# A change to a kernel

A Trainium2 kernel in raw Bass. Each change is traced through the code before it is run; then its result is given, and at the end why.

## The inputs

From the reference program:

~~~python
D_MODEL = 1024
BATCH = 1
SEQ = 1024
DEPTH = 2
DEC_BATCH = 8
DEC_SEQ = 4
PAST_LEN = 256
PAGE_SIZE = 128
N_A_LAYERS = DEPTH // 2
N_B_LAYERS = DEPTH - N_A_LAYERS
D_RNN = D_MODEL
N_LRU_BLOCKS = 8
LRU_BLOCK = D_RNN // N_LRU_BLOCKS
LRU_C = 8.0
CONV_A_WIDTH = 4
N_HEADS = 16
HEAD_DIM = D_MODEL // N_HEADS
D_FF = 3 * D_MODEL
CONV_F_WIDTH = 3
Q_BLOCK = 128
FORGET_BIAS_OFFSET = 3.0
RMS_EPS = 1e-6
kernel_name = "yoco_hawk_fox_convffn_step"
~~~

The reference program's inputs, by name, type and shape:

~~~text
x_prompt: float32 [1, 1024, 1024]
x_sample: float32 [8, 4, 1024]
cache_k: float32 [20, 128, 16, 64]
cache_v: float32 [20, 128, 16, 64]
cache_logf: float32 [20, 128, 16]
state_lru_h: float32 [1, 8, 1024]
state_lru_conv: float32 [1, 8, 3, 1024]
state_ffn_conv: float32 [2, 8, 2, 3072]
page_table: int32 [8, 2]
norm_a_g: float32 [1, 1024]
w_a_in: float32 [1, 1024, 2048]
conv_a_w: float32 [1, 4, 1024]
conv_a_b: float32 [1, 1024]
w_a_gate: float32 [1, 8, 128, 256]
b_a_gate: float32 [1, 8, 256]
lru_lambda: float32 [1, 1024]
w_a_out: float32 [1, 1024, 1024]
norm_f_g: float32 [2, 1024]
w_f_in: float32 [2, 1024, 6144]
conv_f_w: float32 [2, 3, 3072]
conv_f_b: float32 [2, 3072]
w_f_out: float32 [2, 3072, 1024]
norm_kv_g: float32 [1024]
w_kv: float32 [1024, 2064]
b_forget: float32 [16]
norm_b_g: float32 [1, 1024]
w_q: float32 [1, 1024, 1024]
w_o: float32 [1, 1024, 1024]
norm_out_g: float32 [1024]
~~~

## The kernel

This version passes the check below. Parts that the changes do not touch are left out, as marked.

~~~python
from contextlib import ExitStack
import numpy as np
import concourse.bass as bass
from concourse import mybir
F32 = mybir.dt.float32
F32R = mybir.dt.float32r
BF16 = mybir.dt.bfloat16
I32 = mybir.dt.int32
ALU = mybir.AluOpType
ACT = mybir.ActivationFunctionType
P = 128
D = 1024
KT = D // P
SEQ = 1024
DB, DS = 8, 4
NS = DB * DS
T = SEQ + NS
CH = T // 3
TAIL = SEQ - 2 * CH
NH, HD = 16, 64
NHP = NH // 2
PAST, PAGE = 256, 128
NPG = PAST // PAGE
# ... lines 24 to 27 left out
NQB = SEQ // P
# ... lines 29 to 34 left out
B_CONSTS = 6 + DB * NPG
# ... lines 36 to 43 left out
J_O = J_QKV + 3 * NHP
# ... lines 45 to 51 left out
PVS = 1 + NQB
def hybrid_step_kernel(nc, ins, outs):
    ctx = ExitStack()
    with ctx:
        base = (nc.sbuf_base + 31) // 32 * 32
        end = [base]
        def at(name, shape, dt, offset):
            return nc.alloc_sbuf_tensor_at(name, shape, dt, offset=offset)
# ... lines 60 to 64 left out
        def sem(name):
            return ctx.enter_context(nc.semaphore(name))
        o_x7 = end[0] + 4 * (KT - 1) * T
        X = at("X", [P, KT, T], F32, region(KT * T))
        o_x = region(2 * KT * T)
        end_x = o_x + 8 * KT * T
        XH = at("XH", [P, KT, T], F32R, o_x)
        XL = at("XL", [P, KT, T], F32R, o_x + 4 * KT * T)
# ... lines 73 to 79 left out
        RS = at("RS", [P, T], F32, region(T))
# ... lines 81 to 84 left out
        ident = at("ident", [P, P], F32, region(P))
        cvec = at("cvec", [P, 2], F32, region(8))
        ptab = at("ptab", [1, DB * NPG], I32, region(16))
# ... lines 88 to 93 left out
        RW = SEQ + WA - 1 + DB * (DS + WA - 1)
# ... lines 95 to 101 left out
        XCH = at("XCH", [P, T], F32R, o); o += 4 * T
# ... lines 103 to 107 left out
        SQ = [GR[:, 0, :], GR[:, 1, :], GI[:, 0, :], GI[:, 1, :], TM[:, 0, :], TM[:, 1, :], U[:, 0, :], U[:, 1, :]]
        aS = at("aS", [P, KT, DB, DS + 1], F32, o_c)
        bS = at("bS", [P, KT, DB, DS + 1], F32, o_c + 4 * 320)
        apar = at("apar", [P, KT, 8], F32, o_s)
        clam = at("clam", [P, KT, 2], F32, o_s + 4 * 64)
        cst = at("cst", [P, KT, DB, WA - 1], F32, o_s + 4 * 80)
        cop = at("cop", [P, KT, WA - 1], F32, o_s + 4 * 272)
        cos = at("cos", [P, KT, DB, WA - 1], F32, o_s + 4 * 296)
        hl = at("hl", [P, KT, 1 + DB], F32, o_c + 4 * 640)
        FYH = at("FYH", [P, FT, T], F32R, o_y)
        FYL = at("FYL", [P, FT, T], F32R, o_y + 4 * FT * T)
        GW = SEQ + WF - 1 + DB * (DS + WF - 1)
# ... lines 120 to 125 left out
        fst = at("fst", [P, FT, DB, WF - 1], F32, o_s + 4 * 24)
        fop = at("fop", [P, FT, WF - 1], F32, o_s + 4 * 120)
        fos = at("fos", [P, FT, DB, WF - 1], F32, o_s + 4 * 136)
# ... lines 129 to 131 left out
        QHL, KHH, KLL = [], [], []
        for h in range(2):
            QHL.append(at(f"QHL{h}", [P, SEQ], F32R, o)); o += 4 * SEQ
            KHH.append(at(f"KHH{h}", [P, SEQ], F32R, o)); o += 4 * SEQ
        KLL.append(at("KLL0", [P, SEQ], F32R, o)); o += 4 * SEQ
        KLL.append(at("KLL1", [P, SEQ], F32R, o_x7))
        KLL1_last = at("KLL1_last", [P, SEQ], F32R, o_y)
        NF_last = at("NF_last", [P, SEQ], F32, o_y + 4 * T)
        YO = at("YO", [P, KT, 2, T], F32R, o_y)
        YOH, YOL = YO[:, :, 0, :], YO[:, :, 1, :]
        VV = at("VV", [P, NQB, 4, HD], F32R, o); o += 8 * SEQ
        SB = at("SB", [P, 2, SEQ], F32, o); o += 8 * SEQ
        o_p = o
        PTH = [at("PTH", [P, NQB, 2, P], F32R, o_p), at("PTH_odd", [P, NQB // 2, 2, P], F32R, o_u)]
        PTL = [at("PTL", [P, NQB, 2, P], F32R, o_p + 8 * SEQ),
               at("PTL_odd", [P, NQB // 2, 2, P], F32R, o_u + 4 * SEQ)]
        VS = at("VS", [P, T], F32, o_p + 12 * SEQ)
        o += 12 * SEQ + 4 * T
        NF = at("NF", [P, SEQ], F32, o); o += 4 * SEQ
        DFc = at("DFc", [P, DK], F32, o); o += 4 * DK
        SEL = at("SEL", [P, 2 * NS], F32, o); o += 8 * NS
        QD = at("QD", [P, DB, 2, DS], F32, o); o += 8 * NS
        assert o <= end_y
        CC = at("CC", [P, DB, PAST], F32, o_u)
        QXd = at("QXd", [P, DB, DB * 2 * DS + 2 * DS], F32, o_c)
# ... lines 157 to 163 stand in the diff
        LP = at("LP", [P, NPG, DB, NH], F32, o_p + 12 * DK)
        LNX = at("LNX", [NS, DB, NH], F32, o_p + 12 * DK + 4 * 256)
        ON16 = at("ON16", [NH, SEQ], F32, o_p + 12 * DK + 4 * 384)
        maskF = at("maskF", [P, P], F32, o_p + 8 * SEQ + 4 * 512)
        o_t = o_c + 4 * 864
        nmax = at("nmax", [P, UNITS], F32, o_t)
        lsum = at("lsum", [P, UNITS], F32, o_t + 4 * 32)
        linv = at("linv", [P, UNITS], F32, o_t + 4 * 64)
        bfg = at("bfg", [NH, 1], F32, o_t + 4 * 96)
        identB = at("identB", [P, P], BF16, o_t + 4 * 128)
        maskB = at("maskB", [P, P], BF16, o_t + 4 * 192)
        psum = ctx.enter_context(nc.psum_tensor("psum", [P, 8, 512], F32))
        def acc(slot):
            return psum[:, 3 * slot:3 * slot + 3, 0:CH]
        S_ps = psum[:, 0:2, :].rearrange("p a b -> p (a b)")
        O_ps = psum[:, 2, :]
        T_alt = psum[:, 3:5, :].rearrange("p a b -> p (a b)")
        T_ps = psum[:, 6:8, :].rearrange("p a b -> p (a b)")
        HALF = [slice(0, HD), slice(HD, P)]
        def t_unit(c, v):
            return T_alt if c == NHP - 1 and v % 2 else T_ps
        def v_place(c):
            return T_alt if c == NHP - 1 else T_ps
        def pt_buf(bufs, c, d):
            return bufs[d % 2 if c == NHP - 1 else 0]
        def pt_unit(bufs, c, v):
            return pt_buf(bufs, c, (v - 1) // 2)[:, 0:UNIT_OF[v][1] + 1, v % 2, :]
        def t_blocks(c, v):
            i = UNIT_OF[v][1]
# ... lines 193 to 198 stand in the diff
        gain_ld, ones_ld, const_ld, gw_ld = sem("gain_ld"), sem("ones_ld"), sem("const_ld"), sem("gw_ld")
        x_ld = [sem(f"x_ld{n}") for n in range(KT)]
        raw_ld = [sem("raw_ld0"), sem("raw_ld1")]
        w_gained, w_hi, w_ready = sem("w_gained"), sem("w_hi"), sem("w_ready")
        job_done, acc_read = sem("job_done"), sem("acc_read")
        x_hi, x_lo, sq_done, sq_sum = sem("x_hi"), sem("x_lo"), sem("sq_done"), sem("sq_sum")
        ms_done, sqrt_done, rstd_ready = sem("ms_done"), sem("sqrt_done"), sem("rstd_ready")
        gw_hi, gw_lo, lam_step = sem("gw_hi"), sem("gw_lo"), sem("lam_step")
        a_pad, a_win, a_rows, a_conv = sem("a_pad"), sem("a_win"), sem("a_rows"), sem("a_conv")
        xc_done, xc_hi, xc_lo = sem("xc_done"), sem("xc_hi"), sem("xc_lo")
        gate_mm, gate_rd = sem("gate_mm"), sem("gate_rd")
        tanh_done, a0_done, m_done, mm2_done = sem("tanh_done"), sem("a0_done"), sem("m_done"), sem("mm2_done")
        a_done, root_done, ix_done, b_done = sem("a_done"), sem("root_done"), sem("ix_done"), sem("b_done")
        scan_done, hs_done, h_dec = sem("scan_done"), sem("hs_done"), sem("h_dec")
        sq_acc, root_ready, rc_ready, rs_t = sem("sq_acc"), sem("root_ready"), sem("rc_ready"), sem("rs_t")
        col_done = sem("col_done")
        rs_act, rs_dve, x_free = sem("rs_act"), sem("rs_dve"), sem("x_free")
        br_gelu, y_done, y_hi, y_lo = sem("br_gelu"), sem("y_done"), sem("y_hi"), sem("y_lo")
        a_out = sem("a_out")
        f_pad, f_par, f_win, f_rows = sem("f_pad"), sem("f_par"), sem("f_win"), sem("f_rows")
        f_c1, f_c2, f_c3, f_gelu = sem("f_c1"), sem("f_c2"), sem("f_c3"), sem("f_gelu")
        h_done, h_hi, h_lo, f_out = sem("h_done"), sem("h_hi"), sem("h_lo"), sem("f_out")
        b_const, fg_one, fg_step, fg_act = sem("b_const"), sem("fg_one"), sem("fg_step"), sem("fg_act")
        lf_ready, lf_out, nf_out = sem("lf_ready"), sem("lf_out"), sem("nf_out")
        lnt, lnx, df_mm, df_rd, qx_zero = sem("lnt"), sem("lnx"), sem("df_mm"), sem("df_rd"), sem("qx_zero")
        nf_ld, sel_ld, mask_ready = sem("nf_ld"), sem("sel_ld"), sem("mask_ready")
        logits_seen, probs_seen = sem("logits_seen"), sem("probs_seen")
        cc_ld = [sem(f"cc_ld{b}") for b in range(DB)]
        q_hi, q_lo, k_hi, k_lo, qd_done = sem("q_hi"), sem("q_lo"), sem("k_hi"), sem("k_lo"), sem("qd_done")
# ... lines 228 to 233 stand in the diff
        yo_done, y_out = sem("yo_done"), sem("y_out")
        y_mm, y_evicted, y_squared, y_summed = sem("y_mm"), sem("y_evicted"), sem("y_squared"), sem("y_summed")
        y_col, y_root, y_rcol, y_rs = sem("y_col"), sem("y_root"), sem("y_rcol"), sem("y_rs")
        def wait(eng, s, v):
            if not isinstance(v, int) or v > 0:
                eng.wait_ge(s, v)
        def wait_apart(eng, s, v, seen):
            eng.wait_ge(s, v)
            if not isinstance(v, int):
                eng.sem_inc(seen, 1)
        def fixed(first, per, step):
            return (first + per * step, 0, 0) if isinstance(step, int) else (first, per, step)
        def shape_of(J):
            for f in (J_F0, J_F1):
                if f <= J < f + FSTEPS * FJ:
                    return (KT * P if (J - f) % FJ < 2 * FT else FT * P), False
            if J == J_FG:
                return KT * NH, True
            return KT * P, J_QKV <= J < J_O
        def load_weights(sp, src, first, per=0, step=0):
            first, per, step = fixed(first, per, step)
            J, par, (n, _) = first + per * step, first % 2, shape_of(first)
            wait(sp, w_ready, J - 1)
            sp.dma_start(WR[:, par, 0:n], src).then_inc(raw_ld[par], 16)
        def hi_weights(act, first, per=0, step=0):
# ... lines 259 to 267 left out
            nc.scalar.activation(WH[:, par, 0:n], WR[:, par, 0:n], ACT.Copy).then_inc(w_hi, 1)
# ... lines 269 to 276 left out
        def k_step(k, slot, wslot, xh, xl, nk, m=P):
            wh = WH[:, wslot, k * m:(k + 1) * m]
            wl = WL[:, wslot, k * m:(k + 1) * m]
            for w, x, part in ((wh, xh, 0), (wh, xl, 1), (wl, xh, 2)):
                for c in range(3):
                    mm = nc.tensor.matmul(psum[0:m, 3 * slot + c, 0:CH], w, x[:, k, c * CH:(c + 1) * CH],
                                          start=(k == 0 and part == 0), stop=(k == nk - 1 and part == 2),
                                          skip_group_check=True)
            return mm
        def job(pe, first, per, step, xh, xl, nk=KT, before_k=None, after_k=None, m=P, freed=None):
# ... lines 287 to 289 left out
            for k in range(nk):
                if before_k:
                    before_k(k)
                mm = k_step(k, par, par, xh, xl, nk, m)
                if k == nk - 1:
                    mm.then_inc(job_done, 1)
                elif freed is not None:
                    mm.then_inc(freed, 1)
# ... lines 298 to 301 left out
        def split_hi(act, p, d, ready, value, gain=None, split=True):
            act.wait_ge(ready, value)
            if split and gain is None:
                nc.scalar.activation(XH[:, d, :], X[:, d, :], ACT.Copy).then_inc(x_hi, 1)
            elif split:
                nc.scalar.activation(XH[:, d, :], X[:, d, :], ACT.Identity,
# ... lines 308 to 310 left out
            nc.scalar.activation(square_to(d), X[:, d, :], ACT.Square).then_inc(sq_done, 1)
        def split_lo(dve, p, d, gain=None):
            dve.wait_ge(x_hi, KT * p + d + 1)
            if gain is None:
                ins_ = nc.vector.tensor_tensor(XL[:, d, :], X[:, d, :], XH[:, d, :].bitcast(F32), ALU.subtract)
            else:
                ins_ = nc.vector.scalar_tensor_tensor(XL[:, d, :], X[:, d, :], gains[:, gain, d:d + 1],
# ... lines 318 to 347 left out
        def windows(x, start, rows):
            return x[:, start:start + DB * rows].rearrange("p (b r) -> p b r", r=rows)
        def scaled_in(dve, slot, buf, pad, rows):
# ... lines 351 to 355 left out
            return nc.vector.tensor_tensor(
                windows(buf, pad + SEQ, rows)[:, :, pad:rows],
                psum[:, 3 * slot + 2, TAIL:CH].rearrange("p (b r) -> p b r", r=DS),
                RS[:, SEQ:T].rearrange("p (b r) -> p b r", r=DS), ALU.mult)
# ... lines 360 to 363 left out
        def _(sp):
            for n in range(KT):
                sp.dma_start(X[:, n, :], ins["xT"][n]).then_inc(x_ld[n], 16)
# ... lines 367 to 371 left out
            sp.dma_start(ident[:, :], ins["ident"]).then_inc(ones_ld, 16)
# ... lines 373 to 380 left out
            for n in range(KT):
                sp.wait_ge(y_lo, n + 1)
                sp.dma_start(X[:, n, :], ins["xT"][n]).then_inc(x_ld[n], 16)
# ... lines 384 to 418 left out
            page = [sp.value_load(ptab[0:1, j:j + 1], min_val=0, max_val=ins["clf"].shape[0] - 1)
                    for j in range(DB * NPG)]
            for b in range(DB):
                for g in range(NPG):
                    sp.dma_start(LP[:, g, b, :], ins["clf"][page[NPG * b + g]]).then_inc(b_const, 16)
            sp.wait_ge(sq_sum, 7 * 2)
            def load_cache(name, hp):
                for b in range(DB):
                    for g in range(NPG):
                        sp.dma_start(CC[:, b, g * PAGE:(g + 1) * PAGE],
                                     ins[name][page[NPG * b + g], hp]).then_inc(cc_ld[b], 16)
# ... lines 430 to 439 left out
            def keys_twice(c, t, h):
                kll = KLL1_last if c == NHP - 1 and h == 1 else KLL[h]
                sp.wait_ge(k_hi, 2 * c + 1 + h + 4 * t)
                sp.dma_start(KHH[h][HALF[1 - h], :].bitcast(F32), KHH[h][HALF[h], :].bitcast(F32)
                             ).then_inc(kh_dup, 16)
                sp.wait_ge(k_lo, 2 * c + 1 + h + 4 * t)
                sp.dma_start(kll[HALF[1 - h], :].bitcast(F32), kll[HALF[h], :].bitcast(F32)
                             ).then_inc(kl_dup, 16)
            def pair(c, t):
                hp, u0, last = c + 2 * t, UNITS * c + 2 * UNITS * t, c == NHP - 1
# ... lines 450 to 459 left out
                if not last:
                    sp.dma_start(SEL[:, :], ins["sel"][hp + 1]).then_inc(sel_ld, 16)
                    load_weights(sp, ins["wqkv"][hp + 1, 2], J_QKV + 3 * c + 5, 6, t)
                    sp.wait_ge(pv_done, PVS * c + 1 + 2 * PVS * t)
                    load_cache("ck", hp + 1)
                keys_twice(c, t, 1)
                if last:
                    sp.wait_ge(k_out, 16 * NHP)
# ... lines 468 to 471 left out
                if c == NHP - 2:
# ... lines 473 to 487 left out
            for c, (a, b) in enumerate(YCHUNKS):
                for d in range(0, KT, 2):
                    sp.wait_ge(yo_done, KT * c + d + 2)
                    sp.dma_start(outs["y"][d:d + 2, :, a:b].rearrange("d p t -> p d t"),
                                 X[:, d:d + 2, a:b]).then_inc(y_out, 16)
            sp.wait_ge(y_out, 16 * len(YCHUNKS) * KT // 2)
            sp.wait_ge(f_out, 64 * FSTEPS)
            sp.wait_ge(k_out, 16 * NHP)
            sp.wait_ge(v_out, 16 * NHP)
            sp.wait_ge(lf_out, 16)
        @block.gpsimd
        def _(pool):
# ... lines 500 to 503 left out
            def conv_rows(n):
                wait(pool, xc_done, 2 * (n - 1))
                nc.gpsimd.tensor_copy(windows(RB[:, n % 2, :], WA - 1 + SEQ, DS + WA - 1)[:, :, 0:WA - 1],
# ... lines 507 to 509 left out
            for n in range(KT):
                pool.wait_ge(acc_read, rec_job(n) + 1)
                nc.gpsimd.tensor_copy(cop[:, n, :], RB[:, n % 2, SEQ:SEQ + WA - 1]).then_inc(a_rows, 1)
                nc.gpsimd.tensor_copy(cos[:, n, :, :],
                                      windows(RB[:, n % 2, :], WA - 1 + SEQ, DS + WA - 1)[:, :, DS:]
                                      ).then_inc(a_rows, 1)
                if n + 2 < KT:
                    conv_rows(n + 2)
            sum_squares(pool, 1)
            pool.wait_ge(job_done, J_F0)
            nc.gpsimd.memset(GB[:, 0:WF - 1], 0.0).then_inc(f_pad, 1)
            def gain(first, per=0, t=0):
                par, (n, _) = first % 2, shape_of(first)
                w = WR[:, par, 0:n].rearrange("p (k m) -> p k m", k=KT)
                g = gains[:, 3 if first >= J_QKV and (first - J_QKV) % 3 == 0 else 2, :]
                pool.wait_ge(raw_ld[par], 16 * (first // 2 + 1 + per // 2 * t))
                nc.gpsimd.tensor_tensor(w, w, g.unsqueeze(2).to_broadcast([P, KT, n // KT]),
                                        ALU.mult).then_inc(w_gained, 1)
            for d in range(1, KT):
                if d >= KT - 2:
                    gain(J_FG + d - (KT - 2))
                add_square(pool, 2, d)
            gain(J_QKV + 1)
            nc.gpsimd.memset(ON16[:, :], 1.0).then_inc(fg_one, 1)
            pool.wait_ge(b_const, 16 * B_CONSTS)
            pool.wait_ge(ones_ld, 48)
            nc.gpsimd.tensor_copy(identB[:, :], ident[:, :]).then_inc(mask_ready, 1)
            nc.gpsimd.tensor_copy(maskB[:, :], maskF[:, :]).then_inc(mask_ready, 1)
# ... lines 538 to 543 stand in the diff
            over_pairs(pool, pair)
            sum_squares(pool, 3)
            pool.wait_ge(job_done, J_F1)
            nc.gpsimd.memset(GB[:, 0:WF - 1], 0.0).then_inc(f_pad, 1)
        @block.scalar
        def _(act):
            act.wait_ge(a_pad, 1)
            nc.scalar.activation(rcol[:, 9:10], rcol[:, 10:11], ACT.Sqrt).then_inc(root_ready, 1)
            act.wait_ge(gain_ld, 16)
            for d in range(KT):
                act.wait_ge(x_ld[d], 16)
                nc.scalar.activation(YH[:, d, :], X[:, d, :], ACT.Identity,
                                     scale=gains[:, 0, d:d + 1]).then_inc(x_hi, 1)
                nc.scalar.activation(SQ[d], X[:, d, :], ACT.Square).then_inc(sq_done, 1)
                if d < 2:
                    hi_weights(act, d)
            act.wait_ge(gw_ld, 16)
            nc.scalar.activation(GWH[:, :, :], GWR[:, :, :], ACT.Copy).then_inc(gw_hi, 1)
            act.wait_ge(ones_ld, 48)
            for func, n in ((ACT.Exp, 1), (ACT.Ln, 2)):
                act.wait_ge(lam_step, n)
                nc.scalar.activation(clam[:, :, 0], clam[:, :, 0], func,
                                     bias=(0.0 if func == ACT.Exp else cvec[:, 1:2])).then_inc(lam_step, 1)
            nc.scalar.activation(rcol[:, 11:12], rcol[:, 10:11], ACT.Sqrt).then_inc(root_ready, 1)
            act.wait_ge(col_done, 1)
# ... lines 569 to 572 left out
            nc.scalar.activation(RS[:, 512:SEQ], psum[:, 6, :], ACT.Copy).then_inc(rs_act, 1)
            def conv_hi(n):
                act.wait_ge(xc_done, 2 * (n + 1))
                wait(act, gate_mm, 3 * n)
                nc.scalar.activation(XCH[:, :], XC[:, n % 2, 0:T], ACT.Copy).then_inc(xc_hi, 1)
# ... lines 578 to 593 left out
            def coefficients(n, weights=None):
# ... lines 595 to 601 left out
                nc.scalar.activation(aS[:, n, :, 1:], TM[:, n % 2, SEQ:T].rearrange("p (b r) -> p b r", r=DS),
# ... lines 603 to 608 left out
            def y_split_hi(n):
# ... lines 610 to 614 left out
                nc.scalar.activation(YH[:, n, :], X[:, n, :], ACT.Copy).then_inc(y_hi, 1)
# ... lines 616 to 654 left out
            def conv_rows(f):
                nc.scalar.activation(windows(GB[:, :], WF - 1 + SEQ, DS + WF - 1)[:, :, 0:WF - 1],
                                     fst[:, f, :, :], ACT.Copy).then_inc(f_win, 1)
            def ffn(L, step, last):
# ... lines 659 to 661 left out
                for j in range(FJ):
# ... lines 663 to 665 left out
                    if j < 2 * FT and j % 2 == 0:
# ... lines 667 to 671 left out
                        nc.scalar.activation(fop[:, f, :], GB[:, SEQ:SEQ + WF - 1], ACT.Copy).then_inc(f_rows, 1)
                        nc.scalar.activation(fos[:, f, :, :],
                                             windows(GB[:, :], WF - 1 + SEQ, DS + WF - 1)[:, :, DS:],
                                             ACT.Copy).then_inc(f_rows, 1)
                        if f + 1 < FT:
                            conv_rows(f + 1)
                    elif j < 2 * FT:
                        act.wait_ge(h_done, F + 1)
                        nc.scalar.activation(FYH[:, f, :], U[:, f % 2, :], ACT.Copy).then_inc(h_hi, 1)
# ... lines 681 to 700 left out
            def queries_hi(c, t, h):
# ... lines 702 to 704 left out
                nc.scalar.activation(QHL[h][HALF[h], :], QS[HALF[h], 0:SEQ], ACT.Copy).then_inc(q_hi, 1)
            def keys_hi(c, t, h):
# ... lines 707 to 710 left out
                nc.scalar.activation(KHH[h][HALF[h], :], KS[HALF[h], 0:SEQ], ACT.Copy).then_inc(k_hi, 1)
            def values_hi(c, t):
                wait(act, pv_done, PVS * c + 2 * PVS * t)
                act.wait_ge(v_t, 1 + 2 * c + 4 * t)
                nc.scalar.activation(VV[:, :, 1:3, :],
                                     v_place(c)[:, 0:SEQ].rearrange("p (a h d) -> p a h d", h=2, d=HD),
                                     ACT.Copy).then_inc(v_hi, 1)
                act.wait_ge(v_t, 2 + 2 * c + 4 * t)
                nc.scalar.activation(VN[:, :], O_ps[0:NS, 0:P], ACT.Copy).then_inc(vn_rd, 1)
            def pair(c, t):
                hp, u0 = c + 2 * t, UNITS * c + 2 * UNITS * t
                def jq(r):
                    return J_QKV + 3 * c + r, 6, t
                if c == 0:
                    queries_hi(0, 0, 0)
                    keys_hi(0, 0, 0)
                for v in range(UNITS + 3):
                    if v == 2:
                        queries_hi(c, t, 1)
                    if v == 3:
                        keys_hi(c, t, 1)
                    if v == Q_SLOT and c < NHP - 1:
                        queries_hi(c + 1, t, 0)
                    if v == K_SLOT and c < NHP - 1:
                        keys_hi(c + 1, t, 0)
                    if v < UNITS:
                        rows, n = (2 * NS, DK) if v == 0 else (P, P * (UNIT_OF[v][1] + 1))
                        act.wait_ge(s_read, u0 + v + 1)
                        nc.scalar.activation(SB[0:rows, v % 2, 0:n], SB[0:rows, v % 2, 0:n], ACT.Exp,
                                             bias=nmax[0:rows, v:v + 1], scale=-1.0,
                                             accum_out=lsum[0:rows, v:v + 1]).then_inc(e_done, 1)
                    if v == 0:
                        values_hi(c, t)
# ... lines 744 to 761 stand in the diff
                    elif v >= 5 and v % 2:
                        d = (v - 5) // 2
                        h = UNIT_OF[2 * d + 2][0]
                        act.wait_ge(pv_done, PVS * c + d + 2 + 2 * PVS * t)
                        nc.scalar.activation(out_double(d, hp), o_double(d)[HALF[1 - h], :],
                                             ACT.Copy).then_inc(o_half, 1)
                    if v in SPLIT_SLOTS and c < NHP - 1:
                        hi_weights(act, *jq(4 + SPLIT_SLOTS.index(v)))
                    if c == NHP - 1 and v == UNITS - 1:
                        act.wait_ge(qk_done, UNITS * NHP)
                        act.wait_ge(k_out, 16 * NHP)
                        o_split_hi(0)
                    if c == NHP - 1 and v == UNITS:
                        o_split_hi(1)
            def o_split_hi(d):
                nc.scalar.activation(YO[:, d, 0, :], X[:, d, :], ACT.Copy).then_inc(o_hi, 1)
            over_pairs(act, pair)
            o_split_hi(2)
            act.wait_ge(pv_done, PVS * NHP)
            act.wait_ge(v_out, 16 * NHP)
            for d in range(3, KT - 1):
                o_split_hi(d)
            act.wait_ge(o_half, PVS * NHP)
            act.wait_ge(o_read, NQB * NHP)
            o_split_hi(KT - 1)
# ... lines 787 to 802 left out
            for c, (a, b) in enumerate(YCHUNKS):
                act.wait_ge(y_evicted, c + 1)
                act.wait_ge(sq_sum, 7 * 3 + 5)
                nc.scalar.activation(U[:, 1, a:b], X[:, KT - 1, a:b], ACT.Square).then_inc(y_squared, 1)
# ... lines 807 to 811 left out
        def _(pe):
            def stream_ready(p):
                return lambda k: pe.wait_ge(x_lo, KT * p + k + 1)
            def gate_chunk(n, c):
# ... lines 816 to 822 left out
                cols = slice(c * CH, (c + 1) * CH)
                for g in range(2):
                    wh, wl = GWH[:, n, g * P:(g + 1) * P], GWL[:, n, g * P:(g + 1) * P]
                    nc.tensor.matmul(psum[:, 6 + g, 0:CH], wh, XCH[:, cols], start=True, stop=False)
                    nc.tensor.matmul(psum[:, 6 + g, 0:CH], wh, XCL[:, cols], start=False, stop=False)
                    mm = nc.tensor.matmul(psum[:, 6 + g, 0:CH], wl, XCH[:, cols], start=False, stop=True)
                mm.then_inc(gate_mm, 1)
# ... lines 830 to 838 left out
            for i in range(9):
                m = min(P, T - P * i)
                mm = nc.tensor.matmul(psum[0:m, 6, i:i + 1], SQ[0][:, P * i:P * i + m], ones[:, 0:1],
                                      start=(i == 0), stop=(i == 8), skip_group_check=True)
            mm.then_inc(col_done, 1)
            k_step(KT - 1, 0, 0, YH, YL, KT).then_inc(job_done, 1)
            pe.wait_ge(rc_ready, 1)
            for i in range(8):
                mm = nc.tensor.transpose(psum[:, 7 - i // 4, P * (i % 4):P * (i % 4 + 1)],
                                         rcol[:, i:i + 1].to_broadcast([P, P]), ident[:, :])
                if i % 4 == 3:
                    mm.then_inc(rs_t, 1)
            nc.tensor.transpose(psum[:, 2, CH:CH + NS], rcol[0:NS, 8:9].to_broadcast([NS, P]),
                                ident[0:NS, 0:NS]).then_inc(rs_t, 1)
# ... lines 853 to 895 left out
            nc.tensor.transpose(psum[0:NS, 7, 0:NH], VS[0:NH, SEQ:T], ident[0:NH, 0:NH]).then_inc(lnt, 1)
# ... lines 897 to 904 left out
            nc.tensor.matmul(S_ps[:, 0:DK], LNX[:, :, :].rearrange("p b h -> p (b h)"), CN[:, :],
                             start=False, stop=True).then_inc(df_mm, 1)
            def pair(c, t):
                u0, last = UNITS * c + 2 * UNITS * t, c == NHP - 1
                steps = [] if last else [(r, k) for r in range(3) for k in range(KT)]
                def project():
# ... lines 911 to 917 left out
                    mm = k_step(k, 1, first % 2, XH, XL, KT)
                    if k == KT - 1:
                        mm.then_inc(job_done, 1)
                def values():
                    pe.wait_ge(acc_read, J_QKV + 3 * c + 3 + 6 * t)
                    wait(pe, pt_lo, (UNITS - 1) * (c + 2 * t))
                    for kb in range(NQB):
                        mm = nc.tensor.transpose(v_place(c)[:, P * kb:P * (kb + 1)], VS[:, P * kb:P * (kb + 1)],
                                                 ident[:, :])
                    mm.then_inc(v_t, 1)
                    wait(pe, o_half, PVS * c + 2 * PVS * t)
                    wait(pe, o_read, NQB * c + 2 * NQB * t)
                    nc.tensor.transpose(O_ps[0:NS, 0:P], VS[:, SEQ:T], ident[:, :]).then_inc(v_t, 1)
                def logits(v):
                    if v > 0 or c > 0:
                        pe.wait_ge(s_read, u0 + v)
                    if v == 0:
# ... lines 935 to 939 left out
                        for b in range(DB):
                            pe.wait_ge(cc_ld[b], 32 * (2 * c + 1) + 128 * t)
                            nc.tensor.matmul(S_ps[0:2 * NS, 0:PAST], QX[:, b, :], CC[:, b, :],
# ... lines 943 to 954 left out
                    q, n = slice(P * i, P * (i + 1)), P * (i + 1)
# ... lines 956 to 961 left out
                    nc.tensor.matmul(S_ps[:, n - P:n], identB[:, :], maskB[:, :], start=False, stop=True,
                                     skip_group_check=True).then_inc(qk_done, 1)
                def turn(v):
                    to = t_unit(c, v)
                    if v == (1 if last else 0):
                        pe.wait_ge(v_lo, c + 1 + 2 * t)
                    if v == 0:
                        wait_apart(pe, p_norm, u0 + v + 1, probs_seen)
                        for g in range(2):
                            nc.tensor.transpose(to[:, 2 * NS * g:2 * NS * (g + 1)],
                                                SB[0:2 * NS, 0, PAGE * g:PAGE * (g + 1)],
                                                ident[0:2 * NS, 0:2 * NS])
                        nc.tensor.transpose(to[0:NS, 4 * NS:6 * NS], SB[0:2 * NS, 0, PAST:DK],
                                            ident[0:2 * NS, 0:2 * NS]).then_inc(t_done, 1)
                        return
                    other = v - 2 if last else v - 1
                    if other == 0:
                        pe.wait_ge(pt_hi, u0 + 1)
                    elif other > 0:
                        pe.wait_ge(pt_lo, (UNITS - 1) * c + other + 2 * (UNITS - 1) * t)
                    pe.wait_ge(p_norm, u0 + v + 1)
                    for kb in range(UNIT_OF[v][1] + 1):
                        mm = nc.tensor.transpose(to[:, P * kb:P * (kb + 1)],
                                                 SB[:, v % 2, P * kb:P * (kb + 1)], ident[:, :])
                    mm.then_inc(t_done, 1)
# ... lines 987 to 1003 stand in the diff
                    pe.wait_ge(pt_lo, (UNITS - 1) * c + v + 2 * (UNITS - 1) * t)
                    if d == 0:
                        pe.wait_ge(o_half, PVS * c + 1 + 2 * PVS * t)
                    wait(pe, o_read, NQB * c + d + 2 * NQB * t if c or d else 0)
                    for kb in range(i + 2):
                        b = 0 if kb <= i else 1
                        vv = VV[:, kb, 2 * h:2 * h + 2, :].rearrange("p a d -> p (a d)")
                        for y, part in ((pt_buf(PTH, c, d), 0), (pt_buf(PTL, c, d), 1)):
                            mm = nc.tensor.matmul(o_double(d)[:, P * b:2 * P], vv,
                                                  y[:, kb, b:2, :].rearrange("p a q -> p (a q)"),
                                                  start=(kb == 0 and part == 0), stop=(kb == i + 1 and part == 1),
                                                  skip_group_check=True)
                    mm.then_inc(pv_done, 1)
                if last:
                    logits(0)
                    values()
                    logits(1)
                    for v in range(1, UNITS + 2):
                        if v + 1 < UNITS:
                            logits(v + 1)
                        if v == 2:
# ... lines 1025 to 1030 stand in the diff
                            pe.wait_ge(pt_lo, (UNITS - 1) * NHP - 1)
                            o_k_step(0)
                        if v >= 4 and v % 2 == 0:
                            product((v - 4) // 2)
                    return
                for v in range(UNITS + 2):
                    if v < UNITS:
                        logits(v)
                    if v == 0:
                        values()
                    for _ in range(KSTEPS[v]):
                        project()
                    if v == 2:
                        decode_product()
                    elif v >= 4 and v % 2 == 0:
# ... lines 1046 to 1051 stand in the diff
            over_pairs(pe, pair)
            for k in range(1, KT):
                mm = o_k_step(k)
            mm.then_inc(job_done, 1)
            for d in range(1, KT):
                job(pe, J_O + d, 0, 0, YOH, YOL)
            ffn_layer(1)
            J, par = J_END - 1, (J_END - 1) % 2
            def y_columns(c):
                pe.wait_ge(y_summed, c + 1)
                a, b = YCHUNKS[c]
                tiles = range(a // P, (b + P - 1) // P)
                for i in tiles:
                    m = min(P, b - P * i)
                    mm = nc.tensor.matmul(psum[0:m, 6 + c % 2, i:i + 1], RS[:, P * i:P * i + m], ones[:, 0:1],
                                          start=(i == tiles[0]), stop=(i == tiles[-1]), skip_group_check=True)
                mm.then_inc(y_col, 1)
            def y_spread(c):
                pe.wait_ge(y_rcol, c + 1)
                a, b = YCHUNKS[c]
                for i in range(a // P, (b + P - 1) // P):
                    m = min(P, b - P * i)
                    mm = nc.tensor.transpose(psum[:, 3 * (1 - par) + c, P * i - a:P * i - a + m],
                                             rcol[0:m, i:i + 1].to_broadcast([m, P]), ident[0:m, 0:m])
                mm.then_inc(y_rs, 1)
            pe.wait_ge(w_ready, J + 1)
            pe.wait_ge(acc_read, J - 1)
            for c, (a, b) in enumerate(YCHUNKS):
                for k in range(FT):
                    wh, wl = WH[:, par, k * P:(k + 1) * P], WL[:, par, k * P:(k + 1) * P]
                    for w, h, part in ((wh, FYH, 0), (wh, FYL, 1), (wl, FYH, 2)):
                        mm = nc.tensor.matmul(psum[:, 3 * par + c, 0:b - a], w, h[:, k, a:b],
                                              start=(k == 0 and part == 0), stop=(k == FT - 1 and part == 2),
                                              skip_group_check=True)
                    if k == FT - 1:
                        mm.then_inc(y_mm, 1)
# ... lines 1088 to 1095 left out
        def _(dve):
            for d in range(KT):
                dve.wait_ge(x_hi, d + 1)
                nc.vector.scalar_tensor_tensor(YL[:, d, :], X[:, d, :], gains[:, 0, d:d + 1],
# ... lines 1100 to 1127 left out
            def rec_in(n):
# ... lines 1129 to 1132 left out
                scaled_in(dve, J % 2, RB[:, b, :], WA - 1, DS + WA - 1).then_inc(acc_read, 1)
                lo_weights(dve, J + 2)
            def conv(n):
# ... lines 1136 to 1152 left out
                nc.vector.scalar_tensor_tensor(
                    XC[:, b, SEQ:T].rearrange("p (b r) -> p b r", r=DS),
                    windows(RB[:, b, :], SEQ + 3, DS + 3)[:, :, 0:DS], apar[:, n, 0:1],
                    windows(XC[:, b, :], SEQ + 3, DS + 3)[:, :, 0:DS],
# ... lines 1157 to 1179 left out
            def state(n):
# ... lines 1181 to 1184 left out
                nc.vector.tensor_tensor(bS[:, n, :, 1:], GI[:, b, SEQ:T].rearrange("p (b r) -> p b r", r=DS),
                                        GR[:, b, SEQ:T].rearrange("p (b r) -> p b r", r=DS), ALU.mult).then_inc(b_done, 1)
                dve.wait_ge(a_done, 2 * (n + 1))
                dve.wait_ge(b_done, 2 * (n + 1))
                nc.vector.tensor_tensor_scan(X[:, n, 0:SEQ], TM[:, b, 0:SEQ], GI[:, b, 0:SEQ], 0.0,
# ... lines 1190 to 1193 left out
                nc.vector.tensor_copy(hl[:, n, 0:1], X[:, n, SEQ - 1:SEQ]).then_inc(h_dec, 1)
                dve.wait_ge(hs_done, n + 1)
                nc.vector.tensor_copy(hl[:, n, 1:], bS[:, n, :, DS]).then_inc(h_dec, 1)
            def branch_y(n):
# ... lines 1198 to 1200 left out
                nc.vector.tensor_tensor(X[:, n, 0:SEQ], U[:, b, 0:SEQ], X[:, n, 0:SEQ], ALU.mult).then_inc(y_done, 1)
                nc.vector.tensor_tensor(X[:, n, SEQ:T].rearrange("p (b r) -> p b r", r=DS),
                                        U[:, b, SEQ:T].rearrange("p (b r) -> p b r", r=DS),
                                        bS[:, n, :, 1:], ALU.mult).then_inc(y_done, 1)
            def y_split_lo(n):
                dve.wait_ge(y_hi, n + 1)
                nc.vector.tensor_tensor(YL[:, n, :], X[:, n, :], YH[:, n, :].bitcast(F32),
# ... lines 1208 to 1245 left out
            for d in range(KT):
# ... lines 1247 to 1249 left out
                nc.vector.tensor_tensor(thirds(X[:, d, :]), acc(J % 2), thirds(X[:, d, :]),
# ... lines 1251 to 1254 left out
            def ffn(L, step, last):
# ... lines 1256 to 1265 left out
                for j in range(FJ - (last and L == 1)):
# ... lines 1267 to 1269 left out
                    if j < 2 * FT and j % 2 == 0:
                        wait(dve, f_rows, 2 * F)
                        scaled_in(dve, slot, GB, WF - 1, DS + WF - 1).then_inc(acc_read, 1)
# ... lines 1273 to 1287 left out
                        nc.vector.scalar_tensor_tensor(
                            CB[:, c, SEQ:T].rearrange("p (b r) -> p b r", r=DS),
                            windows(GB[:, :], SEQ + 2, DS + 2)[:, :, 0:DS], fpar[:, f, 0:1],
                            windows(CB[:, c, :], SEQ + 2, DS + 2)[:, :, 0:DS],
# ... lines 1292 to 1302 left out
                    else:
                        d = j - 2 * FT
                        nc.vector.tensor_tensor(thirds(X[:, d, :]), acc(slot), thirds(X[:, d, :]),
# ... lines 1306 to 1349 left out
            nc.vector.tensor_copy(LNX[:, :, :], psum[0:NS, 7, 0:NH].unsqueeze(1).to_broadcast([NS, DB, NH])
# ... lines 1351 to 1358 left out
            dve.wait_ge(df_mm, 1)
# ... lines 1360 to 1362 left out
            def decode_queries(c, t):
                wait(dve, qk_done, UNITS * (c - 1) + 1 + 2 * UNITS * t if c else 0)
                for h in range(2):
                    q = QS[HALF[h], SEQ:T].rearrange("p (b j) -> p b j", j=DS)
                    nc.vector.tensor_copy(QXd[HALF[h], :, DS * h:DS * (h + 1)], q).then_inc(qd_done, 1)
                    nc.vector.tensor_copy(QD[HALF[h], :, h, :], q).then_inc(qd_done, 1)
            def queries_lo(c, t, h):
                dve.wait_ge(q_hi, 2 * c + 1 + h + 4 * t)
                nc.vector.tensor_tensor(QHL[h][HALF[1 - h], :], QS[HALF[h], 0:SEQ],
                                        QHL[h][HALF[h], :].bitcast(F32), ALU.subtract).then_inc(q_lo, 1)
            def keys_lo(c, t, h):
# ... lines 1374 to 1376 left out
                if c == NHP - 1 and h == 1:
                    dve.wait_ge(q_lo, 2 * NHP)
                    dve.wait_ge(qd_done, 4 * NHP)
                kll = KLL1_last if c == NHP - 1 and h == 1 else KLL[h]
                nc.vector.tensor_tensor(kll[HALF[h], :], KS[HALF[h], 0:SEQ],
                                        KHH[h][HALF[h], :].bitcast(F32), ALU.subtract).then_inc(k_lo, 1)
# ... lines 1383 to 1387 left out
            def add_halves(c, t, d):
                h = UNIT_OF[2 * d + 2][0]
                x = out_double(d, c + 2 * t)
                dve.wait_ge(o_half, PVS * c + d + 2 + 2 * PVS * t)
                nc.vector.tensor_tensor(x, o_double(d)[HALF[h], :], x, ALU.add).then_inc(o_read, 1)
            def pair(c, t):
# ... lines 1394 to 1401 left out
                def maximum(v):
                    rows, n = (2 * NS, DK) if v == 0 else (P, P * (UNIT_OF[v][1] + 1))
                    bias = DM if v == 0 else NF_last if c == NHP - 1 and v > NQB else NF
# ... lines 1405 to 1418 left out
                def probs_lo(v):
                    if v == 1:
                        dve.wait_ge(v_out, 16 * (c + 1) + 32 * t)
                    dve.wait_ge(pt_hi, u0 + v + 1)
# ... lines 1423 to 1429 left out
                if c == NHP - 1:
# ... lines 1431 to 1473 left out
            def o_split_lo(d):
                dve.wait_ge(o_hi, d + 1)
                nc.vector.tensor_tensor(YO[:, d, 1, :], X[:, d, :], YO[:, d, 0, :].bitcast(F32),
# ... lines 1477 to 1481 left out
            for d in range(KT):
                dve.wait_ge(job_done, J_O + d + 1)
                nc.vector.tensor_tensor(thirds(X[:, d, :]), acc((J_O + d) % 2), thirds(XH[:, d, :].bitcast(F32)),
# ... lines 1485 to 1487 left out
                nc.vector.tensor_tensor(X[:, d, :], X[:, d, :], XL[:, d, :].bitcast(F32),
# ... lines 1489 to 1495 left out
            def y_evict(c):
                a, b = YCHUNKS[c]
                dve.wait_ge(y_mm, c + 1)
                nc.vector.tensor_tensor(X[:, KT - 1, a:b], psum[:, 3 * par + c, 0:b - a], X[:, KT - 1, a:b],
# ... lines 1500 to 1508 left out
            def y_scale(c, tiles):
# ... lines 1510 to 1512 left out
                for d in tiles:
                    nc.vector.scalar_tensor_tensor(X[:, d, a:b], X[:, d, a:b], gains[:, 5, d:d + 1],
# ... lines 1515 to 1530 left out
def over_pairs(eng, pair):
    pair(0, 0)
    with eng.Fori(0, (NHP - 4) // 2) as t:
        pair(1, t)
        pair(2, t)
    for c in range(NHP - 3, NHP):
        pair(c, 0)
def _constants():
    keys, t = np.arange(PAST), np.arange(PAGE)
    first = np.where(t[:, None] <= keys[None, :], -1.0 / SCALE, 0.0)
    second = np.where(t[:, None] + PAGE <= keys[None, :], -1.0 / SCALE, 0.0)
    new = np.full((PAGE, NS), -1.0 / SCALE)
    b, j = np.arange(NS) // DS, np.arange(NS) % DS
    own = (b[:, None] == b[None, :]) & (j[:, None] <= j[None, :])
    cn = np.concatenate([np.zeros((NS, PAST)), np.where(own, -1.0 / SCALE, 0.0)], axis=1)
    rb, rj = np.arange(2 * NS) // (2 * DS), np.arange(2 * NS) % DS
# ... lines 1547 to 1549 left out
    rh = np.arange(2 * NS) // DS % 2
    sel = np.stack([(row[:, None] // NH == rb[None, :]) & (row[:, None] % NH == 2 * hp + rh[None, :])
                    for hp in range(NHP)])
    q = np.arange(P)
    f = np.float32
    return {
        "ones": np.full((P, P), 1.0 / D, f), "ident": np.eye(P, dtype=f),
# ... lines 1557 to 1567 left out
def kernel(x_prompt, x_sample, cache_k, cache_v, cache_logf, state_lru_h, state_lru_conv, state_ffn_conv,
# ... lines 1569 to 1582 left out
    arrays = {
# ... lines 1584 to 1593 left out
        "h0": c(np.pad(_vec(a["state_lru_h"][0]).transpose(0, 2, 1)[..., None], ((0, 0),) * 3 + ((0, DS),))),
# ... lines 1595 to 1597 left out
        "fst": c(a["state_ffn_conv"].reshape(2, DB, WF - 1, FSTEPS, FT, P).transpose(0, 3, 5, 4, 1, 2)),
# ... lines 1599 to 1606 left out
        "ck": c(a["cache_k"].reshape(n_phys, PAGE, NHP, P).transpose(0, 2, 3, 1)),
        "cv": c(a["cache_v"].reshape(n_phys, PAGE, NHP, P).transpose(0, 2, 1, 3)),
        **_constants(),
    }
    out_shapes = {
        "y": (KT, P, T), "k": (NHP, P, T), "v": (NHP, P, T), "logf": (NH, T), "hlast": (P, KT, 1 + DB),
        "conv_p": (P, KT, WA - 1), "conv_s": (P, KT, DB, WA - 1),
        "ffn_p": (2, FSTEPS, P, FT, WF - 1), "ffn_s": (2, FSTEPS, P, FT, DB, WF - 1),
# ... lines 1615 to 1628 left out
    h = o["hlast"].transpose(2, 1, 0).reshape(1 + DB, D)
    return (
        yp.reshape(1, SEQ, D), ys.reshape(DB, DS, D),
# ... lines 1632 to 1634 left out
        ks.reshape(DB, DS, *heads), vs.reshape(DB, DS, *heads), c(o["logf"][:, SEQ:].T).reshape(DB, DS, NH),
        c(h[None, 1:]), c(o["conv_s"].transpose(2, 3, 1, 0)).reshape(1, DB, WA - 1, D),
        c(o["ffn_s"].transpose(0, 4, 5, 1, 3, 2)).reshape(2, DB, WF - 1, DF),
    )
~~~

## The check

Each version is built for the chip and then run in the instruction-level simulator with its race detector on. The run must end, and the outputs must be finite and agree with the reference within bounds. A version can fail by a data race, a semaphore race, a deadlock, NaN or inf, wrong values, a read of memory that it has not written, or a refusal by the build. The simulator fills memory that was never written with NaN and refuses most reads of bytes that still belong to an earlier tile.

## Change 1, to the kernel above

~~~diff
--- before.py
+++ after.py
@@ -157,7 +157,9 @@
         QX = QXd[:, :, :].rearrange("p a b -> p (a b)")[:, 0:2 * NS * DB].rearrange("p (b c) -> p b c", b=DB)
         DM = at("DM", [2 * NS, DK], F32, o_c + 4 * 576)
         VN = at("VN", [NS, P], F32, o_p + 8 * SEQ)
-        PTD = at("PTD", [P, 3 * 2 * NS], F32, o_p + 8 * SEQ + 4 * P)
+        PTN = at("PTN", [NS, 2 * NS], F32, o_p + 8 * SEQ + 4 * P)
+        PTX = at("PTX", [P, NPG, DB, 2 * NS], F32, o_p + 4 * SEQ)
+        PTXd = [at(f"PTX{g}", [P, DB, 2 * NS + 2 * DS], F32, o_p + 4 * SEQ + 8 * NS * DB * g) for g in range(NPG)]
         C0 = at("C0", [P, DK], F32, o_p)
         C1 = at("C1", [P, DK], F32, o_p + 4 * DK)
         CN = at("CN", [NS, DK], F32, o_p + 8 * DK)
@@ -193,6 +195,8 @@
             return t_unit(c, v)[:, 0:P * (i + 1)].rearrange("p (k q) -> p k q", q=P)
         def o_double(d):
             return O_ps[:, 2 * P * (d % 2):2 * P * (d % 2 + 1)]
+        def dec_home(c):
+            return X[0:2 * NS, c if c > NHP - 4 else KT - 2, 0:P]
         def out_double(d, hp):
             h, i = UNIT_OF[2 * d + 2]
             return X[HALF[h], hp, P * i:P * (i + 2)]
@@ -228,6 +232,7 @@
         v_t, v_hi, v_lo, vn_rd = sem("v_t"), sem("v_hi"), sem("v_lo"), sem("vn_rd")
         qk_done, s_read, e_done, rl_done = sem("qk_done"), sem("s_read"), sem("e_done"), sem("rl_done")
         p_norm, t_done, pt_hi, pt_lo = sem("p_norm"), sem("t_done"), sem("pt_hi"), sem("pt_lo")
+        ptx_zero, zero_seen, dec_out, dec_t = sem("ptx_zero"), sem("zero_seen"), sem("dec_out"), sem("dec_t")
         pv_done, o_half, o_read = sem("pv_done"), sem("o_half"), sem("o_read")
         k_out, v_out, kh_dup, kl_dup = sem("k_out"), sem("v_out"), sem("kh_dup"), sem("kl_dup")
         o_hi, o_lo, res_done = sem("o_hi"), sem("o_lo"), sem("res_done")
@@ -538,6 +543,11 @@
             gain(J_QKV + 2)
             gain(J_QKV + 3)
             def pair(c, t):
+                if c == 0:
+                    pool.wait_ge(df_mm, 1)
+                else:
+                    wait_apart(pool, pv_done, PVS * c - 1 + 2 * PVS * t, zero_seen)
+                nc.gpsimd.memset(PTX[:, :, :, :], 0.0).then_inc(ptx_zero, 1)
                 for r in (4, 5, 6):
                     if J_QKV + 3 * c + r < J_O:
                         gain(J_QKV + 3 * c + r, 6, t)
@@ -744,18 +754,25 @@
                     if v == 1:
                         act.wait_ge(t_done, u0 + v)
                         T0 = t_unit(c, 0)
-                        nc.scalar.activation(PTD[:, 0:4 * NS], T0[:, 0:4 * NS], ACT.Copy)
-                        nc.scalar.activation(PTD[0:NS, 4 * NS:6 * NS], T0[0:NS, 4 * NS:6 * NS],
-                                             ACT.Copy).then_inc(pt_hi, 1)
+                        nc.scalar.activation(PTN[:, :], T0[0:NS, 4 * NS:6 * NS], ACT.Copy)
+                        act.wait_ge(ptx_zero, c + 1 + 2 * t)
+                        for g in range(NPG):
+                            turned = nc.scalar.activation(
+                                PTXd[g][:, :, 0:2 * DS],
+                                T0[:, 2 * NS * g:2 * NS * (g + 1)].rearrange("p (b r) -> p b r", b=DB), ACT.Copy)
+                        turned.then_inc(pt_hi, 1)
                     elif 2 <= v <= UNITS:
                         act.wait_ge(t_done, u0 + v)
                         if v >= 4 and v % 2 == 0:
                             act.wait_ge(pv_done, PVS * c + v // 2 - (c == NHP - 1) + 2 * PVS * t)
                         nc.scalar.activation(pt_unit(PTH, c, v - 1), t_blocks(c, v - 1), ACT.Copy).then_inc(pt_hi, 1)
+                    if v == 2:
+                        act.wait_ge(pv_done, PVS * c + 1 + 2 * PVS * t)
+                        nc.scalar.activation(dec_home(c), O_ps[0:2 * NS, 0:P], ACT.Copy).then_inc(dec_out, 1)
                     if v == 3:
-                        act.wait_ge(pv_done, PVS * c + 1 + 2 * PVS * t)
+                        act.wait_ge(dec_t, c + 1 + 2 * t)
                         for h in range(2):
-                            o_d = O_ps[HALF[h], 0:2 * NS].rearrange("p (b h j) -> p b h j", h=2, j=DS)
+                            o_d = O_ps[HALF[h], P:P + 2 * NS].rearrange("p (b h j) -> p b h j", h=2, j=DS)
                             last_ = nc.scalar.activation(X[HALF[h], hp, SEQ:T].rearrange("p (b j) -> p b j", j=DS),
                                                          o_d[:, :, h, :], ACT.Copy)
                         last_.then_inc(o_half, 1)
@@ -987,17 +1004,20 @@
                 def decode_product():
                     pe.wait_ge(pt_hi, u0 + 1)
                     pe.wait_ge(vn_rd, c + 1 + 2 * t)
-                    nc.tensor.matmul(O_ps[:, 0:2 * NS], VN[:, :], PTD[0:NS, 4 * NS:6 * NS],
+                    nc.tensor.matmul(O_ps[0:2 * NS, 0:P], PTN[:, :], VN[:, :],
                                      start=True, stop=False, skip_group_check=True)
                     for b in range(DB):
                         pe.wait_ge(cc_ld[b], 32 * (2 * c + 2) + 128 * t)
                         for g in range(NPG):
-                            cols = slice(2 * NS * g + 2 * DS * b, 2 * NS * g + 2 * DS * (b + 1))
-                            mm = nc.tensor.matmul(O_ps[:, 2 * DS * b:2 * DS * (b + 1)],
-                                                  CC[:, b, PAGE * g:PAGE * (g + 1)], PTD[:, cols],
+                            mm = nc.tensor.matmul(O_ps[0:2 * NS, 0:P], PTX[:, g, b, :],
+                                                  CC[:, b, PAGE * g:PAGE * (g + 1)],
                                                   start=False, stop=(b == DB - 1 and g == NPG - 1),
                                                   skip_group_check=True)
                     mm.then_inc(pv_done, 1)
+                def decode_turn():
+                    wait_apart(pe, dec_out, c + 1 + 2 * t, probs_seen)
+                    nc.tensor.transpose(O_ps[:, P:P + 2 * NS], dec_home(c),
+                                        ident[0:2 * NS, 0:2 * NS]).then_inc(dec_t, 1)
                 def product(d):
                     v = 2 * d + 2
                     h, i = UNIT_OF[v]
@@ -1025,6 +1045,8 @@
                             decode_product()
                         if v <= UNITS:
                             turn(v - 1)
+                        if v == 3:
+                            decode_turn()
                         if v == UNITS + 1:
                             pe.wait_ge(w_ready, J_O + 1)
                             pe.wait_ge(acc_read, J_O)
@@ -1046,6 +1068,8 @@
                         product((v - 4) // 2)
                     if 1 <= v <= UNITS:
                         turn(v - 1)
+                    if v == 3:
+                        decode_turn()
             def o_k_step(k):
                 pe.wait_ge(o_lo, k + 1)
                 return k_step(k, J_O % 2, J_O % 2, YOH, YOL, KT)
~~~

### Trace

1. Diff hunks in order.
 - Buffers: PTD goes. PTN [32,64] takes o_p+8704. PTX [128,2,8,64] takes o_p+4096, and two PTXd views have row pitch 72.
 - `dec_home(c)`: a [64,128] piece of X.
 - Semaphores ptx_zero, zero_seen, dec_out and dec_t.
 - Pool: a memset of PTX per pair.
 - ACT: v=1 writes PTN and the PTX diagonal; v=2 copies O_ps[0:64,0:128] to dec_home; v=3 reads O_ps columns 128:192.
 - PE: `decode_product` swaps operands; `decode_turn` transposes back, called at v=3 in both loops.

2. Diagonal geometry. PTX row b starts at element 64b and its own columns at 64b+8b = 72b, which is the pitch of `PTXd[g]` (2*NS+2*DS = 72). View g starts 8*32*8 = 2048 bytes on, the size of one g plane (8*64*4). View 1 is declared 2304 bytes long, reaching 256 bytes into VN. Does a write go there? Only `[:, :, 0:2 * DS]` is written, and b=7 covers elements 504..511, ending at byte 2048. The access stays inside PTX.

3. The product. With `PTX[:, g, b, :]` stationary [128 tokens, 64] and CC moving [128 tokens, 128 features], the output is [64,128]. For b=3 only rows 24..31 are nonzero, holding T0 columns 64g+24..64g+31. PTN [32,64] with VN [32,128] gives the same shape with start=True; the 16 following matmuls cover identical bytes with start=False. Transposing [64,128] with a 64x64 identity gives [128,64], columns in (b h j) order, as `o_d` splits them at P:P+64. All are fp32 and legal. The result matches the old one.

4. PTX against PTH. PTH spans o_p..+8192 at 1024 bytes per kb, so PTX covers kb 4..7. Which units touch those? PTH_odd has only four kb, so every odd d has i+2 <= 4. The four large products therefore sit on even d, including d=0. Unit 1 is then large, and ACT writes it over PTX at v=2. Is the decode product finished by then? That write waits `t_done, u0 + v`, u0+2, incremented by turn(1). PE issues turn(1) after decode_product at v=2 in both loops. The Trainium skill (PSUM page) says matmuls start and complete in program order, so the increment implies PTX was read. Unit 2 follows later. PTL unit 1 over PTN waits pt_hi u0+2, which is further down the same chain.

5. Memset against the previous pair. Pool waits pv_done at PVS*c-1: c=1,t=0 gives 8; c=1,t=1 gives 26 (real pair 3, 27-1); c=7 gives 62. That leaves only product 7 open. Product 7 is odd, hence kb 0..3, bytes below 4096, and ACT and DVE accesses to units 15 and 16 stay there too. Product 6 waits pt_lo for unit 14, so the hi writes and lo reads of the upper half have ended. Disjoint bytes close it.

6. Memset in pair 0. LP (o_p+3456..4480), LNX (4480..4992) and ON16 (4992..9088) overlap PTX. The df_mm increment is on the last matmul reading LNX and CN, and the LP matmuls precede it on PE. ON16 is read by instructions in omitted lines; whether all precede the LNX copy on DVE cannot be seen. The printed lines show no ON16 reader after it.

7. Zero before diagonal. ACT waits `ptx_zero, c + 1 + 2 * t`: 1 for pair 0, 4 for c=1,t=1 (real pair 3), 8 for the last. Pool gives one increment per pair. pt_hi sits on the second PTX activation, behind PTN on the FIFO ACT queue. PE waits pt_hi u0+1, so no unwritten PTX byte is read.

8. PSUM bank 2. values() waits o_half and o_read for all the previous pair before writing O_ps, and decode_product waits vn_rd. ACT reads [0:64,0:128] after pv_done PVS*c+1. PE's next bank 2 write is decode_turn, which waits dec_out c+1. ACT then waits dec_t before columns 128:192. product(0), which writes columns 0:256, waits o_half PVS*c+1, incremented after both half reads. T_alt uses banks 3-4 and project uses slot 1, banks 3-5. No group is open when the transpose clears bits. No collision remains.

9. dec_home. Real pairs 0..4 use X tile 6; pairs 5, 6 and 7 use their own tile. Is the tile live? Residuals are kept in XH and XL during attention (`thirds(XH...)` later), and X[:, hp] collects outputs from pair hp on. Tile 6 gets its outputs first in pair 6, after that pair's dec_t. Tile 7 aliases KLL[1], which pair 6 uses for its last logits; pair 7 uses KLL1_last, and ACT's v=2 write follows a pair 7 t_done, later on PE. Out_double writes on tiles 5..7 begin at v=5, after ACT has waited dec_t at v=3, and DVE additions wait a later o_half. Reuse of tile 6 by the next pair is likewise behind dec_t.

10. Deadlock. ACT now stops at v=2 for pv_done instead of v=3. PE reaches decode_product with logits(2), or logits(3) in the last pair, needing s_read u0+2 or u0+3, which rest on ACT exp up to v=2 at most. ACT gives pt_hi u0+2 before the stop. The cv load stands in omitted SP lines ahead of the pv_done wait; the visible k_hi wait for h=1 comes after that. decode_turn at PE v=3 needs dec_out, already given at ACT v=2. ACT at v=3 needs s_read u0+4 and t_done u0+3, both fed by PE work before decode_turn.

11. Pool progress. The memset precedes gains for jobs 3c+4..3c+6. It needs only product 6 of the previous pair, and that product uses none of these weights. Pair c-1's last gain, 3c+3, is consumed by ACT's split slots inside pair c-1, assuming three slots, so Pool arrives in time.

12. Semaphores. zero_seen and probs_seen have no printed waiters, and each is incremented by one engine. dec_out, dec_t and ptx_zero each rise once per pair from one engine with monotone targets.

13. Weighing. No printed line gives a fault. The riskiest new access is PTX inside PTH's upper half: the front is closed by `pool.wait_ge(df_mm, 1)` or the PVS*c-1 wait, and the back by ACT's t_done u0+2 wait behind decode_product. The unseen ON16 readers and the omitted SP order leave some doubt. The forecast is a pass.

Verdict before the run: it passes the check (chance of passing: 83 in 100).

### Result

The version read memory that it had not written, or went out of bounds.

~~~text
RuntimeError: Attempt to read data for sbuf tensor PTX_118 (id: 75) accessed memory that's potentially conflicting with
  - PTX0_119 (line 59, 
~~~

## Trying a fix

The message, cut after "(line 59,", refuses a read through PTX_118 (id 75) of bytes that PTX0_119 conflicts with. Pool zeroes them through `PTX`. ACT then writes the diagonals through `PTXd[g]`, but `at(f"PTX{g}", ...)` allocates each of these as a tensor of its own, so those bytes pass to PTX0 or PTX1. `decode_product` next reads `PTX[:, g, b, :]`, with elements 512g + 72b to 512g + 72b + 7 owned by the other tensor. The semaphores order this correctly; the list of separate allocations is the fault. A repair must give memset, diagonal writes and matmul reads one owner, as `QX` and `QXd` have. One flat tensor of 1024 + 64 elements yields the zeroed rows and both 72-pitch views; cutting the views there leaves every use unchanged and mends PTX1 too.

~~~diff
--- before.py
+++ after.py
@@ -159,6 +159,8 @@
         VN = at("VN", [NS, P], F32, o_p + 8 * SEQ)
         PTN = at("PTN", [NS, 2 * NS], F32, o_p + 8 * SEQ + 4 * P)
-        PTX = at("PTX", [P, NPG, DB, 2 * NS], F32, o_p + 4 * SEQ)
-        PTXd = [at(f"PTX{g}", [P, DB, 2 * NS + 2 * DS], F32, o_p + 4 * SEQ + 8 * NS * DB * g) for g in range(NPG)]
+        PTXf = at("PTX", [P, NPG * DB * 2 * NS + 2 * DS * DB], F32, o_p + 4 * SEQ)
+        PTX = PTXf[:, 0:NPG * DB * 2 * NS].rearrange("p (g b c) -> p g b c", g=NPG, b=DB)
+        PTXd = [PTXf[:, 2 * NS * DB * g:2 * NS * DB * g + DB * (2 * NS + 2 * DS)].rearrange(
+            "p (b c) -> p b c", b=DB) for g in range(NPG)]
         C0 = at("C0", [P, DK], F32, o_p)
         C1 = at("C1", [P, DK], F32, o_p + 4 * DK)
~~~

All accesses to the block matrix now name one tensor, at the same addresses, so the ownership conflict should vanish. Its declared end is 4352 bytes on and reaches 256 bytes into VN, but no access uses that tail; KLL1 already overlaps X while other parts of X are used. View 1 ends at element 1088, exactly the allocation's end. The remaining risk is a fault hidden behind the first read, such as a race on PTX, the X home or left-out lines. Chance of passing: 85 in 100.

The patched version passed the check.

The run confirms that one handle for the memset, the diagonal writes and the matmul reads satisfies the check, and that no second fault lay behind the refusal; the patched version was not run on a chip. The patch only quiets the check: addresses, values, instructions and semaphores are as before. It gives up no overlap and no part of the change. No other printed place needs the same mending.

## Why change 1 failed

The rule that decides the case is the check's own: most reads of bytes that still belong to another tensor are refused, this matmul's among them, and ownership goes by the handle that wrote them, not by address. Before the change, `PTD` was written and read under one handle. By the code, `ptx_zero` orders the zeroing before the diagonal and `pt_hi` orders the diagonal before PE, so a chip would find the intended bytes (not run).

The trace in hindsight. Step 13 went wrong: "No printed line gives a fault." The separate `at(f"PTX{g}", ...)` allocations are printed in the diff. Step 7 closed with "so no unwritten PTX byte is read." That holds by address, but it leaves open which tensor owns the bytes, which is what the check refused. Step 2 had both names in hand, worked out the pitch of 72, and closed with "The access stays inside PTX". That too is true of the addresses, but the access is made under `PTX0` and `PTX1`. The question was under which name the bytes were last written before `PTX[:, g, b, :]` reads them.

The code printed just above the new lines does the same diagonal trick safely: `QX = QXd[:, :, :].rearrange(...)` is a view of `QXd`, not a second `at(...)`. `YOH, YOL` are likewise views of `YO`. The patched version follows that pattern.

In step 4, `PTH_odd` by itself only bounds the odd d. With eight products per pair (`PVS = 1 + NQB`), each filling two of the eight column blocks of one of two heads, exactly four have i+2 <= 4. These are the four odd ones, so the even d do hold the large products. The offsets in step 6, the `pv_done` targets in step 5 and the `ptx_zero` targets in step 7 recount correctly.

To carry over. When a change allocates two SBUF tensors over the same bytes, for different strides or for any other reason, check that every read uses the handle that last wrote each byte; semaphores that order the accesses do not satisfy this checker. A rearranged view of one tensor, as `QX` is of `QXd`, does.
